# A change to a kernel

A Trainium2 kernel in raw Bass. Each change is traced through the code before it is run; then its result is given, and at the end why.

## The inputs

From the reference program:

~~~python
D_MODEL = 1024
BATCH = 1
SEQ = 256
DEPTH = 2
GRID_W = 64
CTX_LEN = 256
HEAD_DIM = 64
N_SLOTS = D_MODEL // HEAD_DIM
CONV_CH = D_MODEL // 2
CONV_W = 3
NA_HEADS = N_SLOTS // 2
NA_ROWS = 8
NA_COLS = 16
SWA_HEADS = N_SLOTS // 2
SWA_KV_HEADS = max(1, SWA_HEADS // 4)
SWA_WINDOW = 128
BLOCK = 128
DIFF_HEADS = N_SLOTS // 4
D_FF = 256 * math.ceil(8 * D_MODEL / 3 / 256)
N_EXPERTS = 8
TOP_K = 2
D_FF_EXPERT = D_FF // 2
ROPE_THETA = 10000.0
EPS = 1e-6
NEG = -1e30
N_EVEN = (DEPTH + 1) // 2
N_ODD = DEPTH // 2
NA_W = NA_HEADS * HEAD_DIM
EV_Q = 3 * CONV_CH + NA_W
EV_KV = 2 * NA_W
EV_OUT = CONV_CH + NA_W
C_Q = SWA_HEADS * HEAD_DIM
C_KV = SWA_KV_HEADS * HEAD_DIM
D_QK = DIFF_HEADS * 2 * HEAD_DIM
D_V = DIFF_HEADS * 2 * HEAD_DIM
OD_Q = C_Q + D_QK
OD_KV = 2 * C_KV + D_QK + D_V
OD_OUT = C_Q + D_V
NORM_EPS = 1e-6
D_FF_2 = 2816
CONV_CH_2 = 1024
CONV_WIDTH = 31
SSM_D_INNER = 1024
SSM_HEAD_DIM = 64
SSM_HEADS = SSM_D_INNER // SSM_HEAD_DIM
SSM_GROUPS = 2
def setup_inputs(seed=0):
    out = dict(first_inputs(seed))
    for name, value in second_inputs(seed + 1).items():
        if name != "x":
            out[name + "_2"] = value
    return out
def setup_inputs(seed=0):
    import zlib
    import numpy as np
    out = dict(_drawn_inputs(seed))
    spreads = {}
    factors = {'ev_q_g': 8.0,
     'ev_k_g': 8.0,
     'ev_rpb': 8.0,
     'od_cq_g': 8.0,
     'od_ck_g': 8.0,
     'od_sink': 8.0,
     'od_dq_g': 6.592,
     'od_dk_g': 3.808,
     'od_lam_q1': 2.892,
     'od_lam_k2': 4.086,
     'od_subln_g': 3.364,
     'conv_dw_b_2': 2.708,
     'conv_ln_b_2': 5.211,
     'ssm_conv_b_2': 3.173}
    for name, (base, spread) in spreads.items():
        noise = np.random.default_rng([zlib.crc32(name.encode()), seed]).standard_normal(out[name].shape)
        drawn = base * np.exp(spread * noise) if base else spread * noise
        out[name] = jnp.asarray(drawn.astype(out[name].dtype))
    for name, factor in factors.items():
        out[name] = (out[name] * factor).astype(out[name].dtype)
    return out
~~~

## The kernel

This version passes the check below. Parts that the changes do not touch are left out, as marked.

~~~python
from contextlib import ExitStack
import concourse.bass as bass
from concourse import mybir
import numpy as np
F32 = mybir.dt.float32
F32R = mybir.dt.float32r
ACT = mybir.ActivationFunctionType
ALU = mybir.AluOpType
AX = mybir.AxisListType
P = 128
TOK = 256
NT = TOK // P
D = 1024
KD = D // P
N = 512
# ... lines 16 to 21 left out
EXPERTS = 8
HYB = 4624
# ... lines 24 to 29 left out
        self.turn = None
        self.per = 0
    def at(self, ahead=0):
        if self.turn is None:
            return self.n + ahead
        return self.turn * self.per + (self.n + ahead)
# ... lines 36 to 51 left out
        self.eng, self.sem, self.plan, self.key, self.n = eng, sem, plan, key, 0
    def put(self, ins, name=None):
        ins.then_inc(self.sem, 1)
        self.n += 1
        for each in name if isinstance(name, tuple) else (name,):
            if each:
                self.plan["new"][each] = (self.key, self.n)
        return ins
    def link(self, ins, name=None):
        self.put(ins, name)
        self.eng.wait_ge(self.sem, self.n)
def constants():
    i = np.arange(P)
    ident = np.eye(P)
    upto = (i[:, None] <= i[None, :]) * 1.0
    after = (i[:, None] > i[None, :]) * 1.0
# ... lines 68 to 73 left out
    before = np.broadcast_to((e[None, :] < e[:, None]).reshape(1, -1) * 1.0, (P, EXPERTS * EXPERTS))
# ... lines 75 to 91 left out
    flat = lambda a: np.ascontiguousarray(np.asarray(a, np.float32).reshape(P, -1))
# ... lines 93 to 97 left out
def program(nc, a, out, plan):
# ... lines 99 to 102 left out
    def sem(name):
        if name not in sems:
            sems[name] = ctx.enter_context(nc.semaphore(name))
        return sems[name]
# ... lines 107 to 109 left out
    hc = sb("hc", [P, NT, D])
# ... lines 111 to 114 left out
    xhi = sb("xhi", [P, KD, TOK], F32R)
    xlo = sb("xlo", [P, KD, TOK], F32R)
    tmp = sb("tmp", [P, NT, D])
# ... lines 118 to 122 left out
    ident, upto, after = kb[:, 0:P], kb[:, P:2 * P], kb[:, 2 * P:3 * P]
    pick_lat, pick_ctx = kb[:, 3 * P:4 * P], kb[:, 4 * P:5 * P]
    before = kb[:, 5 * P:5 * P + 64]
    pick = kb[:, 5 * P + 64:5 * P + 66]
    from0, from1 = kb[:, 5 * P + 66:5 * P + 66 + TOK], kb[:, 5 * P + 67:5 * P + 67 + TOK]
# ... lines 128 to 130 left out
    mod1 = sb("mod1", [P, 4, KD, 2])
    scal1 = sb("scal1", [P, 2, KD, 2])
# ... lines 133 to 138 left out
    logits = sb("logits", [P, NT, EXPERTS])
    rank = sb("rank", [P, NT, EXPERTS])
    gate = sb("gate", [P, NT, EXPERTS])
    dtraw = sb("dtraw", [P, NT, SSM_H])
    ones = sb("ones", [P, P])
    top = sb("top", [P, NT, 8])
    cmp = sb("cmp", [P, EXPERTS * EXPERTS])
# ... lines 146 to 159 left out
    R_F = region("f", hhi=([P, FF // P, TOK], F32R), hlo=([P, FF // P, TOK], F32R), row=([P, 2, N], F32),
# ... lines 161 to 173 left out
    R_G2 = region("g2", p=([P, NT, HYB], F32), x2hi=([P, KD, TOK], F32R), x2lo=([P, KD, TOK], F32R))
    FT = FE // P
    R_M = region("m", hhi=([P, FT, TOK], F32R), hlo=([P, FT, TOK], F32R), xmhi=([P, NT, D], F32R),
# ... lines 177 to 185 left out
    psum = [ctx.enter_context(nc.psum_tensor(f"bank{i}", [P, N], F32)) for i in range(8)]
    G, U, O, T = psum[0:2], psum[2:4], psum[4:6], psum[6:8]
# ... lines 188 to 212 left out
    class Load:
        def __init__(self, eng):
            self.eng, self.r = eng, Count()
        def unit(self, src, kt, n):
            slot = self.r.n % RAWS
            if self.r.n >= RAWS:
                self.eng.wait_ge(sem("w_lo"), twice(self.r, 2 - 2 * RAWS))
            to = raw[slot][:, 0:3:2, 0:n] if kt == 2 else raw[slot][:, 0:kt, 0:n]
            self.eng.dma_start(to, src).then_inc(sem(f"raw_in{slot}"), 16)
            self.r.n += 1
        def after(self, name):
            if not plan["dry"]:
                key, n = old[name]
                self.eng.wait_ge(sem(f"{key}_done"), n)
# ... lines 227 to 229 left out
    class Split:
# ... lines 231 to 239 left out
        def half(self, j):
# ... lines 241 to 243 left out
            rows, n = 2, N
            if self.r.turn is None and self.r.n in self.shapes:
                rows, n = self.shapes[self.r.n][j], self.shapes[self.r.n][2]
# ... lines 247 to 260 left out
        def step(self, between=None):
            ahead = self.until is None or self.r.n < self.until
            if ahead:
                self.half(0)
            self.used.n += 1
            if between:
                self.eng.wait_ge(sem("w_used"), twice(self.used, 0))
                between()
            if ahead:
                self.half(1)
                self.r.n += 1
            if self.beside:
                self.beside(self.steps)
                self.steps += 1
        def last(self, work):
            self.used.n += 1
            work(lambda: self.eng.wait_ge(sem("w_used"), twice(self.used, 0)))
# ... lines 278 to 287 left out
    class Use:
        def __init__(self, eng):
# ... lines 290 to 296 stand in the diff
                if need:
                    need()
                tok = slice(t * P, t * P + P)
                for j, (b0, b1) in enumerate(((0, cut), (cut, kt))):
                    s = (2 * self.r.n + j) % 4
                    if t == 0:
                        self.eng.wait_ge(sem("w_lo"), twice(self.r, j + 1))
                    for k in range(b0, b1):
                        xk_h, xk_l = xh[:, k0 + k, tok], xl[:, k0 + k, tok]
                        w_h, w_l = whi[s][:, k - b0, 0:n], wlo[s][:, k - b0, 0:n]
                        nc.tensor.matmul(bank[:, 0:n], xk_h, w_h, start=start and k == 0, stop=False)
                        nc.tensor.matmul(bank[:, 0:n], xk_h, w_l, start=False, stop=False)
                        ins = nc.tensor.matmul(bank[:, 0:n], xk_l, w_h, start=False, stop=stop and k == kt - 1)
# ... lines 310 to 317 stand in the diff
                return self.tile_by_tile(xh, xl, k0, kt, n, banks, start, stop)
            cut = 1 if kt == 2 else 2
            for j, (b0, b1) in enumerate(((0, cut), (cut, kt))):
                s = (2 * self.r.n + j) % 4
                self.eng.wait_ge(sem("w_lo"), twice(self.r, j + 1))
                need = self.needs.pop(k0 + b0, None)
                if need:
                    need()
                for t, bank in enumerate(banks):
                    for k in range(b0, b1):
                        tok = slice(t * P, t * P + P)
                        xk_h, xk_l = xh[:, k0 + k, tok], xl[:, k0 + k, tok] if xl is not None else None
                        wk = k - b0
                        first = start and k == 0
                        last = stop and k == kt - 1
                        nc.tensor.matmul(bank[:, 0:n], xk_h, whi[s][:, wk, 0:n], start=first, stop=False)
                        ins = nc.tensor.matmul(bank[:, 0:n], xk_h, wlo[s][:, wk, 0:n], start=False,
                                               stop=last and xl is None)
                        if xl is not None:
                            ins = nc.tensor.matmul(bank[:, 0:n], xk_l, whi[s][:, wk, 0:n], start=False,
                                                   stop=last)
                ins.then_inc(sem("w_used"), 1)
            self.r.n += 1
        def tiles_apart(self, xh, xl, n, pairs, ready):
            for t in range(NT):
# ... lines 343 to 356 left out
                if t == 0:
                    ins.then_inc(sem("tile_out"), 1)
# ... lines 359 to 372 left out
    hhi, hlo = R_F["hhi"], R_F["hlo"]
# ... lines 374 to 399 left out
        for at, src in enumerate(units):
# ... lines 401 to 406 left out
    class Ffn:
# ... lines 408 to 411 left out
        def counts(self, per, pairs, ys):
# ... lines 413 to 416 left out
    class FfnPe(Ffn):
# ... lines 418 to 425 left out
        def pair(self, n, former, also=None, later=None):
# ... lines 427 to 440 left out
        def down(self, f, by_tile=False, also=None):
            ws = widths(f)
            last_tile = (len(ws) - 1) * 4
            for c, banks in enumerate((O, U)):
# ... lines 445 to 447 left out
                last = len(down_spans(f, c)) - 1
                for n, (k0, kt) in enumerate(down_spans(f, c)):
# ... lines 450 to 456 stand in the diff
                        self.turn_over(ws[-1])
                    if also:
                        also(c, n)
            self.ys.n += 2
    class FfnAct(Ffn):
        def turned_hi(self, n, tile):
            def work():
                self.eng.wait_ge(sem("turned"), self.pairs.at(0))
                if not isinstance(tile, int):
                    self.eng.wait_ge(sem("turned"), 1)
                for b in range(0, n, TOK):
                    k = min(2, (n - b) // P)
                    at = slice(tile + b // P, tile + b // P + k) if isinstance(tile, int) \
                        else bass.ds(tile + b // P, k)
                    ins = nc.scalar.activation(hhi[:, at, :].rearrange("p k t -> p (k t)"),
                                               T[b // TOK][:, 0:k * TOK], ACT.Copy)
                ins.then_inc(sem("turned_hi"), 1)
            return work
        def pair(self, n, former, tile, roots=None):
            def silu():
# ... lines 477 to 479 left out
                for t in range(NT):
                    ins = nc.scalar.activation(sg[:, t, 0:n], G[t][:, 0:n], ACT.Silu,
                                               scale=row_root(t) if self.raw else 1.0)
# ... lines 483 to 488 left out
        def down(self, f, post=None):
            ws = widths(f)
            last = len(spans(f // P)) - 1
# ... lines 492 to 499 left out
    class FfnDve(Ffn):
        def turned_lo(self, n, tile):
            def work():
                self.eng.wait_ge(sem("turned_hi"), self.pairs.at(0))
                for b in range(0, n, TOK):
                    k = min(2, (n - b) // P)
                    at = slice(tile + b // P, tile + b // P + k) if isinstance(tile, int) \
                        else bass.ds(tile + b // P, k)
                    flat = "p k t -> p (k t)"
                    ins = nc.vector.tensor_tensor(hlo[:, at, :].rearrange(flat), T[b // TOK][:, 0:k * TOK],
                                                  hhi[:, at, :].bitcast(F32).rearrange(flat), ALU.subtract)
                ins.then_inc(sem("turned_lo"), 1)
            return work
        def pair(self, n, former, tile, later=None, roots=None):
# ... lines 514 to 545 left out
                        def work(done):
                            nonlocal done_
                            done_ = done
                            post(c, banks, both)
# ... lines 550 to 574 left out
    class Engine:
        def __init__(self, eng, key):
            self.eng, self.key = eng, key
            self.chain = Chain(eng, sem(f"{key}_done"), plan, key)
            self.put, self.link = self.chain.put, self.chain.link
            self.outs = Count()
        def after(self, *names):
            for name in names:
                if plan["dry"]:
                    continue
                key, n = old[name]
                self.eng.wait_ge(sem(f"{key}_done"), n)
# ... lines 587 to 596 left out
    def project_pe(e, s, xs, cols_, tag, extra=None, order=None, by_tile=False):
        for i, (c, n) in enumerate(blocks(cols_, order)):
            if e.outs.n >= 3:
                e.eng.wait_ge(sem("out_done"), e.outs.n - 2)
            total = sum(k for _, _, k in xs)
            done = 0
            for xh, xl, k in xs:
# ... lines 604 to 610 stand in the diff
            e.outs.n += 1
            if extra:
                extra(i)
    def project_act(e, s, k, cols_, to, extra=None, post=None, order=None, scale=None, roots=None):
        narrow_units(s, k, cols_, order)
        for i, (c, n) in enumerate(blocks(cols_, order)):
            banks = (G, U, O)[e.outs.n % 3]
            def take():
                if post:
                    post(c // N, banks)
                    e.eng.sem_inc(sem("out_done"), 1)
                    return
                if roots and i == 0:
                    roots()
                for t in range(NT):
                    ins = nc.scalar.activation(to(t, c, n), banks[t][:, 0:n], ACT.Copy,
                                               scale=scale(t) if scale else 1.0)
                ins.then_inc(sem("out_done"), 1)
            for u in range(k // P // 4):
                if post and c + N >= cols_ and u == k // P // 4 - 1:
                    s.last(lambda done: post(1, banks, done))
                    e.eng.sem_inc(sem("out_done"), 1)
# ... lines 633 to 651 left out
    def rms_act(e, src, tag, *deps):
        for t in range(NT):
            e.after(*(tiled(dep, t) for dep in deps))
            e.put(nc.scalar.activation(tmp[:, t, :], src[:, t, :], ACT.Square, accum_out=ss[:, t:t + 1]),
                  f"{tag}:ss{t}")
# ... lines 657 to 667 left out
    xf = y[:, :, :].rearrange("p t d -> p (t d)").rearrange("p (k c) -> p k c", k=KD)
# ... lines 669 to 680 left out
    def norm_act(e, src, tag, scale, shift, *deps, between=None):
        banks = norm_banks(e, norm_kind(tag))
        if tag == "in_e0":
            e.after(*deps)
        else:
            rms_act(e, src, tag, *deps)
        if between:
            between()
        for k in range(KD):
            if k % 2 == 0:
                e.after(f"{tag}:xT{k // 2}")
            bank = banks[k // 2][:, (k % 2) * TOK:(k % 2) * TOK + TOK]
            bias = shift(k) if shift else 0.0
            e.put(nc.scalar.activation(xf[:, k, :], bank, ACT.Identity, bias=bias, scale=scale(k)),
                  f"{tag}:xf{k}")
# ... lines 696 to 702 left out
    def norm_dve(e, src, tag, to=None, between=None):
        hi, lo = to or (xhi, xlo)
# ... lines 705 to 716 left out
    def norm_pe(e, tag, *deps):
        banks = norm_banks(e, norm_kind(tag))
        e.after(*deps)
        for t in range(NT):
            e.after(f"{tag}:xn{t}")
            for b in range(4):
                for k in range(2):
                    c = k * TOK + t * P
                    kk = 2 * b + k
                    ins = nc.tensor.transpose(banks[b][:, c:c + P], tmp[:, t, kk * P:kk * P + P], ident)
                if t == NT - 1:
                    e.put(ins, f"{tag}:xT{b}")
# ... lines 729 to 731 left out
        pair = next(i for i in (2, 0, 1) if i not in taken and i != first)
        return (G, U, O)[pair], T
    def raw_pe(e, s, tag, of, posted):
        banks = turn_banks(e, tag, posted)
# ... lines 736 to 752 left out
        banks = turn_banks(e, tag, posted)
# ... lines 754 to 773 left out
        banks = turn_banks(e, tag, posted)
# ... lines 775 to 824 left out
        for n, (row, to) in enumerate(vec_sums(p)):
# ... lines 826 to 841 left out
        at = 0
# ... lines 843 to 882 left out
    GATES = (psum[6], psum[7])
# ... lines 884 to 892 left out
        e.eng.wait_ge(sem("out_done"), outs + c + 1)
# ... lines 894 to 903 left out
        e.eng.wait_ge(sem("out_done"), outs + c + 1)
# ... lines 905 to 913 left out
    def resid_dve(e, hh, tag, outs=None, banks=GATES):
        e.after(tag + ":gate")
        if outs is not None:
            e.eng.wait_ge(sem("out_done"), outs)
        else:
            e.link(nc.vector.tensor_copy(seed[:, 1:2], seed[:, 0:1]))
        for t in range(NT):
            for c in range(2):
                part = y[:, t, c * N:c * N + N]
                e.put(nc.vector.tensor_tensor(part, part, banks[c][:, :], ALU.mult))
            e.eng.wait_ge(e.chain.sem, e.chain.n)
            e.link(nc.vector.tensor_tensor(hh[:, t, :], hh[:, t, :], y[:, t, :], ALU.add),
                   (f"{tag}:h{t}", f"{tag}:h{t}0", f"{tag}:h{t}1", tag + ":h"))
# ... lines 927 to 990 left out
            e.eng.wait_ge(sem("out_done"), e.outs.n - 2)
        bank = (G, U, O)[e.outs.n % 3][0]
        for k0 in (0, 4):
# ... lines 994 to 1010 left out
                e.eng.wait_ge(sem("out_done"), 2)
# ... lines 1012 to 1017 left out
        e.eng.wait_ge(sem("out_done"), 4)
# ... lines 1019 to 1022 left out
            e.eng.wait_ge(sem("out_done"), e.outs.n - 1)
# ... lines 1024 to 1027 left out
        bank = (G, U, O)[e.outs.n % 3][0]
        part, c0 = c // 2, c * N % D
        to = {0: mr[0:4, c0:c0 + N], 1: mr[0:4, D + c0:D + c0 + N], 2: gates[0:4, 0, c0:c0 + N],
              3: late_rows[0:4, c0:c0 + N], 4: late_rows[0:4, D + c0:D + c0 + N],
              5: gates[0:4, 1, c0:c0 + N]}[part]
        def take():
            nc.scalar.activation(to, bank[0:4, :], ACT.Copy).then_inc(sem("out_done"), 1)
# ... lines 1035 to 1046 left out
        banks = norm_banks(e, "first")
        scale, shift = modulated(0, 0, 0)
# ... lines 1049 to 1057 left out
    def mod_columns_dve(e, i, gain, cols_, name, bank=None):
# ... lines 1059 to 1078 left out
        ks = slice(4 * half, 4 * half + 4)
# ... lines 1080 to 1087 left out
        flat = lambda ap: ap[:, 2 * b:2 * b + 2, :].rearrange("p k t -> p (k t)")
# ... lines 1089 to 1120 left out
    def cut_x(e, name, pairs, dep):
        for b in pairs:
            e.after(dep(b))
            cut_pair(e, name, b)
    prob = [tmp[:, i, 0:N] for i in range(2)]
    probT = [tmp[:, i, N:2 * N] for i in range(2)]
    SC, PT = psum[0:2], psum[2:4]
    ITEM = Count()
    def scores_of(it, i):
        bank, n, adds = SC[i % 2], it["n"], it["adds"]
        ins = nc.tensor.matmul(bank[:, 0:n], it["q"], it["k"], start=True, stop=not adds)
# ... lines 1132 to 1135 left out
        kt = it["n"] // P
# ... lines 1137 to 1145 left out
        last = len(items)
# ... lines 1147 to 1175 left out
        def take(i):
            e.eng.wait_ge(sem("prob_turned"), tb + i + 1)
            if i >= 2:
                e.eng.wait_ge(sem("out_ready"), tb + i - 1)
            n = items[i]["n"]
            nc.vector.tensor_copy(probT[i % 2][:, 0:n], PT[i % 2][:, 0:n]).then_inc(sem("probT_done"), 1)
# ... lines 1182 to 1202 left out
        last, place = len(items), odd_places(items)
# ... lines 1204 to 1226 left out
        e.eng.wait_ge(sem("out_done"), e.outs.n)
# ... lines 1228 to 1258 left out
        def take(i):
            u = place[i]
            e.eng.wait_ge(sem("prob_turned"), base + u + 1)
            if u >= 2:
                e.eng.wait_ge(sem("out_ready"), base + u - 1)
            nc.scalar.activation(probT[u % 2], PT[u % 2][:, :], ACT.Copy).then_inc(sem("probT_done"), 1)
# ... lines 1265 to 1283 left out
    def over(col_ap, heads, width):
        return col_ap.rearrange("p (h o) -> p h o", o=1).broadcast_to([P, heads, width])
# ... lines 1286 to 1346 left out
        both = p_e[:, st, t, 1536:2560].rearrange("p (a h d) -> p a h d", a=2, d=HD)
# ... lines 1348 to 1367 left out
                e.eng.wait_ge(sem("out_done"), outs)
# ... lines 1369 to 1384 left out
    def even_lat_act(e, i, outs):
# ... lines 1386 to 1391 left out
        if i in (6, 7):
            if i == 6:
                e.eng.wait_ge(sem("out_done"), outs + 3)
            even_squares_act(e, 0, i - 6)
    def even_ctx_act(e, i, outs):
        if i == 4:
            even_q_out(e, 0, T)
        if i == 6:
            e.eng.wait_ge(sem("out_done"), outs + 3)
# ... lines 1401 to 1417 left out
    def even_ctx_pe(e, i):
# ... lines 1419 to 1431 left out
        if i == 4:
            e.after("convT0", "qk_e:1")
            e.put(turn_pairs(T, rows_(1), 2048), "kT_ps1")
            e.eng.wait_ge(sem("out_done"), e.outs.n - 1)
# ... lines 1436 to 1463 left out
    def conv_tile_dve(e, st, b, to=None, gate=None):
        to = xf if to is None else to
        gate = tmp[:, :, N:2 * N] if gate is None else gate
# ... lines 1467 to 1508 left out
    lamv, sink, nsink, sinke, router, vtop = small.values()
# ... lines 1510 to 1515 left out
    OUT_BANKS = (T, G)
    def odd_out_pe(e, s, last_turn, last_out):
# ... lines 1518 to 1530 left out
        s.needs[6] = second_half
        s.unit(xhi, xlo, 4, 4, N, OUT_BANKS[0], False, True)
# ... lines 1533 to 1548 stand in the diff
            for t in range(NT):
                half = slice((hd % 2) * HD, (hd % 2) * HD + HD)
                kv = hd // 4
# ... lines 1552 to 1585 left out
        e.link(nc.vector.scalar_tensor_tensor(out=c, in0=c, scalar=lame[:, 0:1], in1=den[:, n - 1:n],
                                              op0=ALU.mult, op1=ALU.mult))
        own, other = rows4[(i - 1) % 4], rows4[i % 4]
        e.put(nc.vector.scalar_tensor_tensor(out=other, in0=other, scalar=c, in1=own,
                                             op0=ALU.mult, op1=ALU.add), f"merged{i}")
# ... lines 1591 to 1624 left out
    def odd_products_dve(e, t, parts):
# ... lines 1626 to 1635 left out
        e.eng.wait_ge(e.chain.sem, e.chain.n)
    def odd_keys_pool(e):
        quad = lambda ap: ap.rearrange("p (h a b c) -> p h a b c", a=2, b=2, c=16)
        e.after("lat keys out", "q_turned")
        for t in range(NT):
# ... lines 1641 to 1649 left out
            e.eng.wait_ge(e.chain.sem, e.chain.n)
# ... lines 1651 to 1655 left out
            e.eng.wait_ge(e.chain.sem, e.chain.n)
    def odd_turn_dve(e, t, hd, n):
        at = hd % 16 * HD
# ... lines 1659 to 1668 left out
    def odd_q_act(e, i, outs):
# ... lines 1670 to 1674 left out
        if i == 4:
            e.eng.wait_ge(sem("out_done"), outs + 2)
            for t in range(NT):
                e.put(nc.scalar.activation(sq[:, t, 0:OQ], pl[:, t, 0:OQ], ACT.Square), f"sq_q{t}")
    def odd_q_dve(e, s, i, outs):
# ... lines 1680 to 1684 left out
        if i == 4:
            e.after("odd tables")
            e.eng.wait_ge(sem("out_done"), outs + 2)
# ... lines 1688 to 1696 left out
    def odd_k_act(e, i, outs):
        if i == 0:
            plan["new"]["lat keys out"] = ("out", outs)
            e.eng.wait_ge(sem("out_done"), outs)
# ... lines 1701 to 1711 left out
            e.eng.wait_ge(sem("out_done"), outs + 2)
# ... lines 1713 to 1774 left out
    def odd_twins_pe(e):
        twins, _ = key_banks(e.outs.n)
        e.eng.wait_ge(sem("out_done"), e.outs.n)
# ... lines 1778 to 1792 left out
        twins, _ = key_banks(e.outs.n)
# ... lines 1794 to 1888 left out
        own, at = diff_other[half][:, t * 2 * P:t * 2 * P + 2 * P], 4 * half + 2 * t
# ... lines 1890 to 1919 left out
    mhi, mlo, xmhi, xmlo, ohi, olo, sel, selT, mask, kept, turn, order, slot_of, weight, share, ids = R_M.values()
    flatM = lambda ap: ap.rearrange("p k t -> p (k t)")
    pairs8 = lambda ap: ap.rearrange("p (e j) -> p e j", j=EXPERTS)
# ... lines 1923 to 1926 left out
    UNITS = [(2, 2, n) for n in widths(FE) for _ in range(PER_PAIR)] + \
        [(min(2, kt), max(0, kt - 2), N) for _ in range(2) for _, kt in EXPERT_SPANS]
    EXPERT_SHAPES = UNITS * EXPERTS
    def expert_shapes(s, ahead):
# ... lines 1931 to 1959 stand in the diff
        e.link(nc.vector.tensor_tensor(pairs8(cmp[:, :]), lj, le, ALU.is_gt))
        e.link(nc.vector.tensor_tensor(pairs8(cmp2[:, :]), lj, le, ALU.is_equal))
        e.link(nc.vector.tensor_tensor(cmp2[:, :], cmp2[:, :], before, ALU.mult))
        e.link(nc.vector.tensor_tensor(cmp[:, :], cmp[:, :], cmp2[:, :], ALU.add))
        e.link(nc.vector.tensor_reduce(to, pairs8(cmp[:, :]), AX.X, ALU.add))
    def picked_dve(e, of, to):
        e.link(nc.vector.tensor_tensor(pairs8(cmp[:, :]), pairs8(order[:, :]),
                                       of.rearrange("p (o j) -> p o j", o=1).broadcast_to([P, EXPERTS, EXPERTS]),
# ... lines 1968 to 1992 stand in the diff
        for t in range(NT):
# ... lines 1994 to 2000 stand in the diff
        e.link(nc.vector.tensor_scalar(vtop[:, 4:6], vtop[:, 2:4], 1.0, None, ALU.add))
        e.link(nc.vector.reciprocal(vtop[:, 4:6], vtop[:, 4:6]))
        e.link(nc.vector.tensor_tensor(vtop[:, 6:8], vtop[:, 4:6], vtop[:, 2:4], ALU.mult))
        for t in range(NT):
            e.link(nc.vector.tensor_scalar(gate[:, t, :], rank[:, t, :], 0.0, vtop[:, 4 + t:5 + t], ALU.is_equal,
                                           ALU.mult))
            e.link(nc.vector.tensor_scalar(cmp[:, 0:EXPERTS], rank[:, t, :], 1.0, vtop[:, 6 + t:7 + t],
                                           ALU.is_equal, ALU.mult))
            e.link(nc.vector.tensor_tensor(gate[:, t, :], gate[:, t, :], cmp[:, 0:EXPERTS], ALU.add))
# ... lines 2010 to 2019 stand in the diff
        n = wide(i) * P
        for t in range(NT):
# ... lines 2022 to 2024 left out
        banks = G
# ... lines 2026 to 2036 left out
        for banks, rows in ((G, xmhi), (T, xmlo)):
# ... lines 2038 to 2044 left out
    def gather_act(e, i, r):
        w = wide(i)
        e.after(f"moe_ps{i}{r}")
        for banks, x_ in ((G, xhi), (T, xlo)):
            for j in range(w):
                k0, ks = 4 * r + 2 * j, 4 // w
                e.put(nc.scalar.activation(x_[:, k0:k0 + ks, 0:w * P],
                                           banks[j][:, :].rearrange("p (k t) -> p k t", k=ks), ACT.Copy), f"moe_x{i}{r}")
    def select_act(e, i):
        e.after(f"sel_ps{i}")
        for j in range(wide(i)):
            bank = G[j]
# ... lines 2057 to 2060 left out
    def scatter_pe(e, i):
        w = wide(i)
        e.after(f"selT{i}")
        for c in range(2):
            for t in range(NT):
                bank = sum_banks(i)[c][t]
                for j in range(w):
                    for part in (ohi, olo):
                        first = j == 0 and part is ohi and i == DENSE
                        last = j == w - 1 and part is olo and i == EXPERTS - 1
# ... lines 2071 to 2073 left out
    def experts_pe(e, f):
# ... lines 2075 to 2085 left out
        for i in range(EXPERTS):
# ... lines 2087 to 2108 left out
            for c, banks in enumerate((O, U)):
# ... lines 2110 to 2112 left out
                for u, (k0, kt) in enumerate(EXPERT_SPANS):
                    if c == 0:
                        e.eng.wait_ge(sem("turned_lo"), f.pairs.at(0 if k0 + kt > last_tile else -1))
# ... lines 2116 to 2137 left out
    def experts_act(e, f):
        s = f.s
        def turned_hi(i, n, tile):
            def work():
                e.eng.wait_ge(sem("turned"), f.pairs.at(0))
                for hi_, _, bank in turned_views(i, n, tile):
                    ins = nc.scalar.activation(hi_, bank, ACT.Copy)
                ins.then_inc(sem("turned_hi"), 1)
# ... lines 2146 to 2180 left out
    def experts_dve(e, f):
        s = f.s
        def turned_lo(i, n, tile):
            def work():
                e.eng.wait_ge(sem("turned_hi"), f.pairs.at(0))
                for hi_, lo_, bank in turned_views(i, n, tile):
                    ins = nc.vector.tensor_tensor(lo_, bank, hi_.bitcast(F32), ALU.subtract)
# ... lines 2188 to 2193 stand in the diff
            former = None
            for j, n in enumerate(widths(FE)):
# ... lines 2196 to 2240 left out
        e.eng.wait_ge(e.chain.sem, e.chain.n)
    def post_act(e, s, tag):
# ... lines 2243 to 2246 left out
        def post(c, banks, done=None):
            if done:
                s.tiles_out += 1
                e.eng.wait_ge(sem("tile_out"), s.tiles_out)
# ... lines 2251 to 2262 left out
        def post(c, banks, done=None):
# ... lines 2264 to 2282 left out
        e.link(nc.vector.scalar_tensor_tensor(out=h[:, t, part], in0=y[:, t, part], scalar=ss[:, t:t + 1],
                                              in1=h[:, t, part], op0=ALU.mult, op1=ALU.add),
               (f"{tag}:h{t}{half}", tag + ":h"))
# ... lines 2286 to 2330 left out
        k, at = (PE_TILES[1], i) if i < 8 else (PE_TILES[0], i - 10)
        return [(k, j) for j in range(TAPS_A_STEP * at, TAPS_A_STEP * at + TAPS_A_STEP) if 0 <= j < TAPS]
    def early_conv_act(e, i, outs):
        if i in (4, 5):
            e.eng.wait_ge(sem("out_done"), outs + 2)
# ... lines 2336 to 2372 left out
        e.eng.wait_ge(sem("out_done"), e.outs.n)
# ... lines 2374 to 2401 left out
    def conv_taps_dve(e):
        for group in DVE_TILES:
            e.after(f"hpad{group[-1] // 2}")
            for j in range(TAPS):
                for k in group:
# ... lines 2407 to 2410 left out
                    else:
                        e.eng.wait_ge(e.chain.sem, e.chain.n - len(group) + 1)
# ... lines 2413 to 2416 left out
    def early_conv_dve(e, i, outs, taps):
        if i in (6, 8):
# ... lines 2419 to 2421 left out
            e.eng.wait_ge(sem("out_done"), outs + 3 + half)
# ... lines 2423 to 2476 left out
        for _ in taps:
# ... lines 2478 to 2520 left out
    def early_ssm_act(e):
        e.after("dt abs")
        e.link(nc.scalar.activation(ABS, ABS, ACT.Exp, scale=-1.0))
        e.link(nc.scalar.activation(ABS, ABS, ACT.Ln, bias=onec[:, 0:1]))
        e.link(nc.scalar.activation(srow2[:, 1, :], srow2[:, 1, :], ACT.Exp), "a exp")
        e.eng.wait_ge(sem("out_done"), e.outs.n)
# ... lines 2527 to 2568 left out
    def hyb_conf_pe(e, s, c, k0):
        banks = (G, U, O)[(e.outs.n + c) % 3]
        s.unit(xhi, xlo, k0, 4, N, banks, k0 == 0, False)
    def hyb_ssm_pe(e, s):
        follow(e, s, "ssm")
        for c in range(2):
# ... lines 2575 to 2581 stand in the diff
    def hyb_out_act(e, s, post):
        s.step()
        first, second = ((G, U, O)[(e.outs.n + c) % 3] for c in range(2))
        def take():
            post(0, first)
            e.eng.sem_inc(sem("out_done"), 1)
# ... lines 2588 to 2591 left out
        e.eng.sem_inc(sem("out_done"), 1)
# ... lines 2593 to 2601 left out
    def ssm_pe(e, s):
# ... lines 2603 to 2623 left out
        def diagonal(i):
            c, quad_ = i // 4, i % 4
            bank = psum[4 + 2 * c + quad_ // 2]
# ... lines 2627 to 2667 left out
        e.link(nc.vector.scalar_tensor_tensor(out=DT.rearrange("p t h -> p (t h)"), in0=DT.rearrange("p t h -> p (t h)"),
                                              scalar=0.0, in1=ABS.rearrange("p t h -> p (t h)"),
                                              op0=ALU.max, op1=ALU.add))
        e.link(nc.vector.tensor_scalar(srow2[:, 1, :], srow2[:, 1, :], -1.0, None, ALU.mult))
        e.link(nc.vector.tensor_tensor(ADT, DT, a_step(srow2[:, 1, :]), ALU.mult), "adt")
    def conv4_dve(e, rows_):
        e.after("gpad")
        for j in range(4):
            for b in rows_:
# ... lines 2677 to 2680 left out
                else:
                    e.eng.wait_ge(e.chain.sem, e.chain.n - len(rows_) + 1)
# ... lines 2683 to 2982 left out
    with ctx:
# ... lines 2984 to 3072 left out
        def _(act):
# ... lines 3074 to 3105 left out
            if on(3):
                act.sem_inc(sem("out_done"), 2)
# ... lines 3108 to 3113 left out
                expert_shapes(s, 4)
                for half in range(2):
                    s.step()
# ... lines 3117 to 3123 stand in the diff
                roots = lambda tag: lambda: e.after(f"{tag}:root0", f"{tag}:root1")
                raw_act(e, s, "a0", "res_m", lambda k: gain_b2(0, 0)[:, k:k + 1], None)
# ... lines 3126 to 3151 left out
        def _(dve):
# ... lines 3153 to 3168 left out
            e.eng.wait_ge(sem("out_done"), e.outs.n)
# ... lines 3170 to 3203 left out
            if on(3):
# ... lines 3205 to 3207 left out
                    project_dve(e, s, D, n, order=OD_ORDER[st])
                s.with_(None)
# ... lines 3210 to 3222 stand in the diff
            if on(5):
                roots = lambda tag: lambda: e.after(f"{tag}:root0", f"{tag}:root1")
# ... lines 3225 to 3253 left out
        def _(pe):
# ... lines 3255 to 3274 left out
            e.eng.wait_ge(sem("out_done"), e.outs.n)
            for st in range(2):
# ... lines 3277 to 3279 left out
                e.eng.wait_ge(sem("out_done"), e.outs.n)
# ... lines 3281 to 3286 left out
            if on(2):
                e.eng.wait_ge(sem("out_done"), e.outs.n)
# ... lines 3289 to 3292 left out
            if on(3):
                e.outs.n += 2
                e.after("in_o0:xe1")
                for st, n in enumerate((OW, OW - OQ)):
# ... lines 3297 to 3305 left out
                            IN_O1.turn_pe(e, i - 2)
                    project_pe(e, s, [(xhi, xlo, KD)], n, f"in_o{st}", also, OD_ORDER[st])
# ... lines 3308 to 3314 stand in the diff
            if on(5):
                raw_pe(e, s, "a0", "res_m", None)
# ... lines 3317 to 3324 left out
            if on(6):
# ... lines 3326 to 3330 left out
                e.eng.wait_ge(sem("out_done"), e.outs.n)
                attn_pe(e, ATT0[4], A_ITEMS, lambda e, i: e.after(f"raw{i // 8 - 2}") if i % 8 == 0 and i >= 16
                        else None, "dilqk2", "dilqk5", "masks", "qa last zeros",
                        turn=lambda e, i: dil_before_turn_pe(e, i), aside=lambda e, i: dil_aside_pe(e, i),
# ... lines 3335 to 3338 left out
def kernel(**inputs):
# ... lines 3340 to 3343 left out
    rows, width = TOK // 64, 64
# ... lines 3345 to 3363 left out
~~~

## The check

Each version is built for the chip and then run in the instruction-level simulator with its race detector on. The run must end, and the outputs must be finite and agree with the reference within bounds. A version can fail by a data race, a semaphore race, a deadlock, NaN or inf, wrong values, a read of memory that it has not written, or a refusal by the build. The simulator fills memory that was never written with NaN and refuses most reads of bytes that still belong to an earlier tile. The race detector takes semaphore waits and drains, with what follows from them, as order. Queue order serves between TensorE's matmuls and transposes, except in the row-tile case below; on another engine it does not order a compute instruction's write after an earlier compute instruction's read, whatever the distance. It also counts as data races, when nothing orders them, two engines on one PSUM bank and 32-partition quadrant, reads included; two matmuls from different row tiles of one tiling mode into one bank and quadrant; and two Pool instructions in which different Q7 cores both read or both write the same 16 partitions, the cores being counted from each operand's start partition. A wait on an engine's compute instruction covers its earlier compute instructions. Most reads of SBUF or PSUM bytes last written under another tensor's name are refused, padding included.

## Change 1, to the kernel above

~~~diff
--- before.py
+++ after.py
@@ -290,7 +290,7 @@
             self.eng, self.r = eng, Count()
             self.needs = {}
             self.tiles_out = 0
-        def tile_by_tile(self, xh, xl, k0, kt, n, banks, start, stop, mark=False):
+        def tile_by_tile(self, xh, xl, k0, kt, n, banks, start, stop, mark=None):
             cut = 1 if kt == 2 else 2
             for t, bank in enumerate(banks):
                 need = self.needs.pop((t, k0), None)
@@ -310,8 +310,7 @@
                     if t == len(banks) - 1:
                         ins.then_inc(sem("w_used"), 1)
                 if mark and t == 0:
-                    ins.then_inc(sem("tile_out"), 1)
-                    self.tiles_out += 1
+                    ins.then_inc(sem(mark), 1)
             self.r.n += 1
         def unit(self, xh, xl, k0, kt, n, banks, start, stop):
             if (0, k0) in self.needs:
@@ -450,7 +449,7 @@
                     if c == 0:
                         self.eng.wait_ge(sem("turned_lo"), self.pairs.at(0 if k0 + kt > last_tile else -1))
                     if by_tile and c and n == last:
-                        self.s.tile_by_tile(hhi, hlo, k0, kt, N, banks, False, True, True)
+                        self.s.tile_by_tile(hhi, hlo, k0, kt, N, banks, False, True, "tile_out")
                         continue
                     self.s.unit(hhi, hlo, k0, kt, N, banks, n == 0, n == last)
                     if c == 0 and n == 0:
@@ -604,7 +603,7 @@
                 for k0 in range(0, k, 4):
                     banks = (G, U, O)[e.outs.n % 3]
                     if by_tile and c + N >= cols_ and done + 4 == total:
-                        s.tile_by_tile(xh, xl, k0, 4, n, banks, done == 0, True, True)
+                        s.tile_by_tile(xh, xl, k0, 4, n, banks, done == 0, True, "tile_out")
                     else:
                         s.unit(xh, xl, k0, 4, n, banks, done == 0, done + 4 == total)
                     done += 4
@@ -1533,16 +1532,38 @@
     def odd_resid_pe(e, s):
         loaded(e, "gates1")
         resid_pe(e, "res_o", None, 0, banks=U)
-        s.unit(xhi, xlo, 4, 4, N, OUT_BANKS[1], False, True)
+        s.tile_by_tile(xhi, xlo, 4, 4, N, OUT_BANKS[1], False, True, "odd_tile")
         e.outs.n += 2
     def odd_out_act(e, s):
-        for c, banks in enumerate(OUT_BANKS):
-            def take():
-                for t in range(NT):
-                    ins = nc.scalar.activation(y[:, t, c * N:c * N + N], banks[t][:, :], ACT.Copy)
-                ins.then_inc(sem("out_done"), 1)
-            s.step(take)
+        def take():
+            for t in range(NT):
+                ins = nc.scalar.activation(y[:, t, 0:N], OUT_BANKS[0][t][:, :], ACT.Copy)
+            ins.then_inc(sem("out_done"), 2)
+        s.step(take)
+        e.after("res_o:gate")
+        e.put(nc.scalar.activation(hc[:, 0, 0:N], U[1][:, :], ACT.Copy), "res_o:gate1")
+        s.step()
         e.outs.n += 2
+    def odd_resid_dve(e, s):
+        e.outs.n += 2
+        def work(done):
+            e.after("res_o:gate")
+            e.eng.wait_ge(sem("out_done"), e.outs.n)
+            for t in range(NT):
+                e.put(nc.vector.tensor_tensor(y[:, t, 0:N], y[:, t, 0:N], U[0][:, :], ALU.mult))
+            e.eng.wait_ge(e.chain.sem, e.chain.n)
+            for t in range(NT):
+                e.put(nc.vector.tensor_tensor(h[:, t, 0:N], h[:, t, 0:N], y[:, t, 0:N], ALU.add))
+            e.after("res_o:gate1")
+            for t in range(NT):
+                if t == 0:
+                    e.eng.wait_ge(sem("odd_tile"), 1)
+                else:
+                    done()
+                e.link(nc.vector.tensor_tensor(y[:, t, N:2 * N], OUT_BANKS[1][t][:, :], hc[:, 0, 0:N], ALU.mult))
+                e.link(nc.vector.tensor_tensor(h[:, t, N:2 * N], h[:, t, N:2 * N], y[:, t, N:2 * N], ALU.add),
+                       (f"res_o:h{t}", "res_o:h"))
+        s.last(work)
     def window_items():
         items = []
         for hd in range(8):
@@ -1931,29 +1952,52 @@
         for i, shape in enumerate(EXPERT_SHAPES):
             s.shapes[s.used.n + ahead + i] = shape
         s.until = s.used.n + ahead
+    MOE_TURN = (O, T)
+    MOE_ROWS = (U, T)
+    moe_scale = lambda k: (scal1[:, 1, k, 0:1], mod1[:, 2, k, 0:1])
+    moe_x = lambda t, k: (xf[:, k, t * P:t * P + P], MOE_TURN[t][k // 4][:, k % 4 * P:k % 4 * P + P])
+    def moe_norm_act(e):
+        rms_act(e, h, "moe", "res_o:h")
+        for t in range(NT):
+            e.after(f"moe:xT{t}0")
+            for k in range(4):
+                to, bank = moe_x(t, k)
+                scale, shift = moe_scale(k)
+                e.put(nc.scalar.activation(to, bank, ACT.Identity, bias=shift, scale=scale), f"moe:xf{t}{k}")
     def moe_norm_dve(e):
         for t in range(NT):
             e.after(f"moe:root{t}")
             e.put(nc.vector.tensor_scalar(tmp[:, t, :], h[:, t, :], ss[:, t:t + 1], None, ALU.mult), f"moe:xn{t}")
+            e.after(f"moe:xT{t}1")
+            for k in range(4, KD):
+                to, bank = moe_x(t, k)
+                scale, shift = moe_scale(k)
+                e.put(nc.vector.tensor_scalar(to, bank, scale, shift, ALU.mult, ALU.add), f"moe:xf{t}{k}")
     def router_pe(e):
-        for k in range(KD):
-            e.after(f"moe:xf{k}")
-            for t in range(NT):
+        for t in range(NT):
+            e.after(f"moe:xn{t}")
+            for k in range(KD):
+                ins = nc.tensor.transpose(moe_x(t, k)[1], tmp[:, t, k * P:k * P + P], ident)
+                if k % 4 == 3:
+                    e.put(ins, f"moe:xT{t}{k // 4}")
+            ks = [k for pair in zip(range(4), range(4, KD)) for k in pair]
+            for k in ks:
+                e.after(f"moe:xf{t}{k}")
                 ins = nc.tensor.matmul(G[t][:, 0:EXPERTS], xf[:, k, t * P:t * P + P],
-                                       router[:, k * EXPERTS:(k + 1) * EXPERTS], start=k == 0, stop=k == KD - 1)
-        e.put(ins, "logits")
+                                       router[:, k * EXPERTS:(k + 1) * EXPERTS], start=k == ks[0], stop=k == ks[-1])
+            e.put(ins, f"logits{t}")
+        at = lambda i: O[i // 2][:, 64 + 8 * i:72 + 8 * i]
         for t in range(NT):
             for k in range(KD):
-                ins = nc.tensor.transpose((T, U)[t][k // 4][:, k % 4 * P:k % 4 * P + P], xf[:, k, t * P:t * P + P],
+                ins = nc.tensor.transpose(MOE_ROWS[t][k // 4][:, k % 4 * P:k % 4 * P + P], xf[:, k, t * P:t * P + P],
                                           ident)
             e.put(ins, f"rows_ps{t}")
-        e.after("masks_moe", "ones")
-        at = lambda i: O[0][:, 64 + 8 * i:72 + 8 * i]
-        nc.tensor.matmul(at(0), upto, mask[:, 0, :], start=True, stop=True)
-        nc.tensor.matmul(at(1), upto, mask[:, 1, :], start=True, stop=False)
-        nc.tensor.matmul(at(1), ones[:, :], mask[:, 0, :], start=False, stop=True)
-        nc.tensor.matmul(at(2), ones[:, :], mask[:, 0, :], start=True, stop=False)
-        e.put(nc.tensor.matmul(at(2), ones[:, :], mask[:, 1, :], start=False, stop=True), "counts")
+            e.after(f"mask{t}", "ones")
+            ins = nc.tensor.matmul(at(0), ones[:, :], mask[:, t, :], start=t == 0, stop=t == NT - 1)
+        e.put(ins, "counts")
+        nc.tensor.matmul(at(2), upto, mask[:, 0, :], start=True, stop=True)
+        nc.tensor.matmul(at(3), upto, mask[:, 1, :], start=True, stop=False)
+        e.put(nc.tensor.matmul(at(3), ones[:, :], mask[:, 0, :], start=False, stop=True), "places")
     def ranks_dve(e, of, to):
         lj = of.rearrange("p (o j) -> p o j", o=1).broadcast_to([P, EXPERTS, EXPERTS])
         le = over(of, EXPERTS, EXPERTS)
@@ -1968,25 +2012,36 @@
                                        ALU.mult))
         e.link(nc.vector.tensor_reduce(to, pairs8(cmp[:, :]), AX.X, ALU.add))
     def router_dve(e):
-        e.after("logits")
-        for t in range(NT):
+        for t in range(NT):
+            e.after(f"logits{t}")
             e.link(nc.vector.tensor_copy(logits[:, t, :], G[t][:, 0:EXPERTS]))
-        for t in range(NT):
             ranks_dve(e, logits[:, t, :], rank[:, t, :])
-            e.link(nc.vector.tensor_scalar(mask[:, t, :], rank[:, t, :], 1.5, None, ALU.is_lt), "masks_moe")
+            e.link(nc.vector.tensor_scalar(mask[:, t, :], rank[:, t, :], 1.5, None, ALU.is_lt), f"mask{t}")
+        e.link(nc.vector.tensor_scalar(kept[:, 1, :], from0[:, 0:EXPERTS], -1.0, EXPERTS - 1.0, ALU.mult, ALU.add))
         for t in range(NT):
             e.link(nc.vector.max(top[:, t, :], logits[:, t, :]))
             e.link(nc.vector.tensor_tensor(vtop[:, t:t + 1], top[:, t, 1:2], top[:, t, 0:1], ALU.subtract), "gap")
         e.after("counts")
-        e.link(nc.vector.tensor_copy(kept[:, 0, :], O[0][:, 80:88]))
-        ranks_dve(e, kept[:, 0, :], turn[:, :])
+        e.link(nc.vector.scalar_tensor_tensor(out=kept[:, 0, :], in0=O[0][:, 64:72], scalar=float(EXPERTS),
+                                              in1=kept[:, 1, :], op0=ALU.mult, op1=ALU.add))
+        e.link(nc.vector.tensor_tensor(pairs8(cmp[:, :]),
+                                       kept[:, 0, :].rearrange("p (o j) -> p o j", o=1).broadcast_to([P, EXPERTS, EXPERTS]),
+                                       over(kept[:, 0, :], EXPERTS, EXPERTS), ALU.is_gt))
+        e.link(nc.vector.tensor_reduce(turn[:, :], pairs8(cmp[:, :]), AX.X, ALU.add))
         e.link(nc.vector.tensor_tensor(pairs8(order[:, :]), over(from0[:, 0:EXPERTS], EXPERTS, EXPERTS),
                                        turn[:, :].rearrange("p (o j) -> p o j", o=1)
                                        .broadcast_to([P, EXPERTS, EXPERTS]), ALU.is_equal))
         picked_dve(e, from0[:, 0:EXPERTS], kept[:, 1, :])
         e.link(nc.vector.tensor_copy(ids[:, :], kept[:, 1, :]), "expert ids")
-        for t in range(NT):
-            e.link(nc.vector.tensor_tensor(mask[:, t, :], mask[:, t, :], O[0][:, 64 + 8 * t:72 + 8 * t], ALU.mult))
+        flat = lambda ap, b: ap[:, 2 * b:2 * b + 2, :].rearrange("p k t -> p (k t)")
+        for b in range(4):
+            e.after(f"moe_c:hi{b}")
+            e.put(nc.vector.tensor_tensor(flat(xlo, b), flat(xf, b), flat(xhi, b).bitcast(F32), ALU.subtract),
+                  (f"moe_c:x{b}", "moe_c:x"))
+    def places_dve(e):
+        e.after("places")
+        for t in range(NT):
+            e.link(nc.vector.tensor_tensor(mask[:, t, :], mask[:, t, :], O[1][:, 80 + 8 * t:88 + 8 * t], ALU.mult))
             picked_dve(e, mask[:, t, :], slot_of[:, t, :])
         gates_dve(e)
     def rows_dve(e):
@@ -1994,7 +2049,7 @@
             e.after(f"rows_hi{t}")
             for b in range(2):
                 rows = slice(b * N, b * N + N)
-                e.put(nc.vector.tensor_tensor(xmlo[:, t, rows], (T, U)[t][b][:, :], xmhi[:, t, rows].bitcast(F32),
+                e.put(nc.vector.tensor_tensor(xmlo[:, t, rows], MOE_ROWS[t][b][:, :], xmhi[:, t, rows].bitcast(F32),
                                               ALU.subtract), "rows_lo")
     def gates_dve(e):
         e.after("gap exp")
@@ -2010,10 +2065,14 @@
             picked_dve(e, gate[:, t, :], weight[:, t, :])
         e.put(nc.vector.tensor_copy(seed[:, 1:2], seed[:, 0:1]), "weights0")
     def router_act(e):
+        flat = lambda ap, b: ap[:, 2 * b:2 * b + 2, :].rearrange("p k t -> p (k t)")
+        for b in range(4):
+            e.after(f"moe:xf1{2 * b + 1}")
+            e.put(nc.scalar.activation(flat(xhi, b), flat(xf, b), ACT.Copy), f"moe_c:hi{b}")
         for t in range(NT):
             e.after(f"rows_ps{t}")
             for b in range(2):
-                e.put(nc.scalar.activation(xmhi[:, t, b * N:b * N + N], (T, U)[t][b][:, :], ACT.Copy), f"rows_hi{t}")
+                e.put(nc.scalar.activation(xmhi[:, t, b * N:b * N + N], MOE_ROWS[t][b][:, :], ACT.Copy), f"rows_hi{t}")
         e.after("gap")
         e.link(nc.scalar.activation(vtop[:, 2:4], vtop[:, 0:2], ACT.Exp), "gap exp")
     def select_dve(e, i):
@@ -2188,6 +2247,7 @@
                 ins.then_inc(sem("turned_lo"), 1)
             return work
         s.first()
+        places_dve(e)
         rows_dve(e)
         for i in range(EXPERTS):
             w = wide(i)
@@ -2575,7 +2635,7 @@
             banks = (G, U, O)[e.outs.n % 3]
             s.unit(R_G2["x2hi"], R_G2["x2lo"], 0, 4, N, banks, False, False)
             if c:
-                s.tile_by_tile(R_G2["x2hi"], R_G2["x2lo"], 4, 4, N, banks, False, True, True)
+                s.tile_by_tile(R_G2["x2hi"], R_G2["x2lo"], 4, 4, N, banks, False, True, "tile_out")
             else:
                 s.unit(R_G2["x2hi"], R_G2["x2lo"], 4, 4, N, banks, False, True)
             e.outs.n += 1
@@ -3117,7 +3177,7 @@
                     diff_turn_act(e, half)
                 odd_out_act(e, s)
             if on(4):
-                norm_act(e, h, "moe", lambda k: scal1[:, 1, k, 0:1], lambda k: mod1[:, 2, k, 0:1], "res_o:h")
+                moe_norm_act(e)
                 router_act(e)
                 experts_act(e, f)
             if on(5):
@@ -3210,13 +3270,10 @@
                 odd_attn_dve(e, ATT0[2], O_ITEMS)
                 expert_shapes(s, 4)
                 diff_out_dve(e, s, ATT0[2])
-                for _ in range(2):
-                    s.step()
-                e.outs.n += 2
-                resid_dve(e, h, "res_o", e.outs.n, banks=U)
+                s.step()
+                odd_resid_dve(e, s)
             if on(4):
                 moe_norm_dve(e)
-                cut_x(e, "moe_c", range(4), lambda b: f"moe:xf{2 * b + 1}")
                 router_dve(e)
                 experts_dve(e, f)
                 resid_dve(e, h, "res_m", banks=(psum[0], psum[6]))
@@ -3308,7 +3365,6 @@
                 odd_attn_pe(e, s, ATT0[2], O_ITEMS, "ckT", "band")
                 odd_resid_pe(e, s)
             if on(4):
-                norm_pe(e, "moe")
                 router_pe(e)
                 experts_pe(e, f)
                 resid_pe(e, "res_m", None, 1, banks=(psum[0], psum[6]))
~~~

### Trace

1. The hunks in order.
- `tile_by_tile`: `mark` becomes a semaphore name, and `self.tiles_out += 1` on the PE side goes. The callers in `down`, `project_pe` and `hyb_ssm_pe` pass `"tile_out"`.
- `odd_resid_pe`: the last unit runs by tile into G, with new semaphore `odd_tile`.
- `odd_out_act`: one take over T, `out_done` by 2, then U[1] copied to `hc[:, 0, 0:N]` as `res_o:gate1`. New `odd_resid_dve`.
- MoE norm: per tile, banks O and T, split between ACT (k 0 to 3) and DVE (k 4 to 7).
- `router_pe`: transposes, logits in G, rows in U and T, counts in O[0], places in O[1].
- `router_dve`: a new sort key, and xlo cut here. `places_dve` is moved into `experts_dve`.
- `rows_dve` and `router_act`: `MOE_ROWS`; ACT cuts xhi.
- The three engine bodies follow suit, and `norm_pe(e, "moe")` goes.

2. `odd_tile`. For t=0 the j loop runs both halves, and `if t == len(banks) - 1: ins.then_inc(sem("w_used"), 1)` is skipped. The last matmul into G[0] then increments `odd_tile` to 1. For t=1 each half increments `w_used`, two in all, as `unit` did. DVE waits `odd_tile >= 1`, reads G[0] (psum 0) while PE writes G[1] (psum 1), then `done()` waits for the full `w_used`. The banks differ, and matmuls complete in program order.

3. Does the Split count still agree? `expert_shapes(s, 4)` sets `until = used.n + 4`. On ACT there are two printed steps, then two in `odd_out_act`, four in all. With r two ahead of used, two steps load and the third and fourth find `r.n == until` and load nothing. On DVE the two former last steps become `s.step()` plus `s.last`, which adds only to `used`. The skipped load is one that the fourth step would not have made. The counters agree.

4. Deadlock at `e.after("res_o:gate")` on ACT: the second step has already run `half(1)` for the last unit, so its weights are split before ACT waits. PE issues the gate after the unit on OUT_BANKS[0], whose `w_used` ACT has already seen. DVE's third step likewise precedes its gate wait. No cycle.

5. `out_done` by 2. ACT increments it only when T is copied, so DVE's wait on `e.outs.n` covers both y halves 0:N. The count no longer proves that G is read. The next writer of G is the logits matmul, behind `moe:xf0k`, behind `moe:xn0`, behind the linked DVE reads of G; so G is covered. The Trainium skill gives increments of 1 as usual for compute semaphores; an increment of 2 on an activation is a small build risk, and no printed line refuses it.

6. Gates. PE writes U[0] and U[1]; DVE reads psum 2 and ACT reads psum 3, which are different banks. DVE reads `hc` after `res_o:gate1`. The adds on `h[:, t, 0:N]` are only put, but the later link that names `res_o:h{t}` covers earlier DVE work. The lines that would show a later reader of `hc` are left out; the printed residuals after this point use h.

7. MoE norm. For t=0, PE waits `moe:xn0`, then transposes k 0-3 into O[0] (psum 4) and k 4-7 into O[1] (psum 5). ACT reads O[0] after `moe:xT00`, while PE may be writing O[1]; DVE reads O[1] after `moe:xT01`. For t=1 the banks are psum 6 and 7. Earlier readers of O and T on ACT precede `moe:root`, and on DVE precede xn, so that chain covers them. xf aliases y: k 0-3 is y[:, 0, :] and k 4-7 is y[:, 1, :]. All of DVE's y reads come before xn. `scal1` and `mod1` on DVE are [P, 1] fp32 pointers, and DVE follows Pool's root.

8. Order of matmuls: `ks` = 0,4,1,5,2,6,3,7, with start at 0 and stop at 7. G[0] is read by DVE after `logits0` while PE works on G[1] or other banks. `mask0` comes from DVE after `logits0`. DVE issues all of `moe_norm_dve`, xn1 and xf14 to xf17 included, before `router_dve`; PE needs `mask0` only after both logits. So no circle forms.

9. Rows and counts. t=0 rows go to psum 2 and 3, whose gate reads preceded xn0. Then `at(0)` = O[0][64:72] with start. t=1 rows go to psum 6 and 7, after every xf1k has read them, then `at(0)` accumulates with start False. Nothing else starts a group in O[0] between. `at(2)` = O[1][80:88] and `at(3)` = O[1][88:96]; the start for `at(3)` clears the bank's bits, not data, as the Trainium skill's PSUM page states, and `at(2)` is already complete. `places_dve` reads `80 + 8 * t`, which matches. DVE reads O[0] after `counts` while PE writes only O[1].

10. Values. kept[1] = 7 - e and key = 8·count + 7 - e, all distinct, with a lower e winning a tie. `is_gt` with j innermost counts keys above e. The old code counted ties where j < e. The order is the same. kept[1] is written by a link before it is read, and is overwritten by `picked_dve` only after the linked read.

11. Cut of xhi and xlo. For b=2 ACT waits `moe:xf15`, which covers xf14 and all earlier DVE xf of tile 0; for b=0, xf11 covers ACT's own. PE's last xhi read ended before DVE's `done()`. DVE subtracts after `moe_c:hi{b}`. ACT waits for nothing from DVE here beyond the norm, so DVE's wait is met.

12. Moved places. `s.first()` now precedes places and gates on DVE. `expert ids` is already linked earlier, so expert loads need not wait on the moved places. Mask is rewritten after `places`, when PE has finished its reads. O[1] is read before any down matmul, since those wait for `turned_lo`, later on DVE. U as a rows bank is drained by `rows_dve`, in the same position after `s.first()` as before; the PE wait for it lies in left-out lines, and `rows_lo` still ends after both tiles. A left-out wait on a removed name such as `moe:xf{k}` cannot be checked.

13. The riskiest new access is PE's transposes into O and T. It closes with `e.after(f"moe:xn{t}")`, which follows every earlier ACT and DVE read. No fault was found in printed lines. The forecast is that the version passes, with residual risk in `hc` and the left-out waits.

Verdict before the run: it passes the check (chance of passing: 77 in 100).

### Result

The version passed the check. It also gave the right result on a Trainium2 chip.

## Why change 1 passed

A near version failed with a data race:

~~~text
PsumBankConflict: PSUM bank conflict (core 0): DVE READ(bank4) and the earlier PE WRITE(bank4) both use PSUM bank 4, partitions 0-31, and nothing orders them: the earlier instruction is PE instruction #4069 and engine DVE is only synchronized with PE instructions through #4066.
Prior Instruction I-15730 :  PE Matmult out=[dt.float32@bank4_set+72:[[512, 128], [1, 8]]] in=[dt.float32@m_mask_set:[[16, 128], [1, 8]], dt.float32@ones_set:[[128, 128], [1, 128]]] start_tensor_calc=False stop_tensor_calc=True tile_size=(128, 128) tile_position=(0, 0)  update:S[pe_done]++1
[cut]
~~~

From that version to this one:

~~~diff
--- before.py
+++ after.py
@@ -1987,5 +1987,5 @@
                                        router[:, k * EXPERTS:(k + 1) * EXPERTS], start=k == ks[0], stop=k == ks[-1])
             e.put(ins, f"logits{t}")
-        at = lambda i: O[0][:, 64 + 8 * i:72 + 8 * i]
+        at = lambda i: O[i // 2][:, 64 + 8 * i:72 + 8 * i]
         for t in range(NT):
             for k in range(KD):
@@ -1994,9 +1994,9 @@
             e.put(ins, f"rows_ps{t}")
             e.after(f"mask{t}", "ones")
-            ins = nc.tensor.matmul(at(2), ones[:, :], mask[:, t, :], start=t == 0, stop=t == NT - 1)
+            ins = nc.tensor.matmul(at(0), ones[:, :], mask[:, t, :], start=t == 0, stop=t == NT - 1)
         e.put(ins, "counts")
-        nc.tensor.matmul(at(0), upto, mask[:, 0, :], start=True, stop=True)
-        nc.tensor.matmul(at(1), upto, mask[:, 1, :], start=True, stop=False)
-        e.put(nc.tensor.matmul(at(1), ones[:, :], mask[:, 0, :], start=False, stop=True), "places")
+        nc.tensor.matmul(at(2), upto, mask[:, 0, :], start=True, stop=True)
+        nc.tensor.matmul(at(3), upto, mask[:, 1, :], start=True, stop=False)
+        e.put(nc.tensor.matmul(at(3), ones[:, :], mask[:, 0, :], start=False, stop=True), "places")
     def ranks_dve(e, of, to):
         lj = of.rearrange("p (o j) -> p o j", o=1).broadcast_to([P, EXPERTS, EXPERTS])
@@ -2023,5 +2023,5 @@
             e.link(nc.vector.tensor_tensor(vtop[:, t:t + 1], top[:, t, 1:2], top[:, t, 0:1], ALU.subtract), "gap")
         e.after("counts")
-        e.link(nc.vector.scalar_tensor_tensor(out=kept[:, 0, :], in0=O[0][:, 80:88], scalar=float(EXPERTS),
+        e.link(nc.vector.scalar_tensor_tensor(out=kept[:, 0, :], in0=O[0][:, 64:72], scalar=float(EXPERTS),
                                               in1=kept[:, 1, :], op0=ALU.mult, op1=ALU.add))
         e.link(nc.vector.tensor_tensor(pairs8(cmp[:, :]),
@@ -2042,5 +2042,5 @@
         e.after("places")
         for t in range(NT):
-            e.link(nc.vector.tensor_tensor(mask[:, t, :], mask[:, t, :], O[0][:, 64 + 8 * t:72 + 8 * t], ALU.mult))
+            e.link(nc.vector.tensor_tensor(mask[:, t, :], mask[:, t, :], O[1][:, 80 + 8 * t:88 + 8 * t], ALU.mult))
             picked_dve(e, mask[:, t, :], slot_of[:, t, :])
         gates_dve(e)
~~~

The place that could break is `e.after("counts")` on DVE. `e.put(ins, "counts")` stands on the second accumulating matmul, and three more matmuls follow it on PE with no wait for DVE's read. In this version `at = lambda i: O[i // 2][:, 64 + 8 * i:72 + 8 * i]` puts the counts at O[0][64:72] (bank 4) and the later groups at O[1][80:88] and O[1][88:96] (bank 5), so DVE's read of O[0] shares no bank with them.

The near version kept all three groups in O[0]. Its message names the write `bank4_set+72`, at(1) there, by PE #4069, while DVE was synchronized through #4066: three matmuls later, the one that carries "places". Columns 72:80 against the read 80:88 are disjoint, but that does not help: the message counts bank 4 and partitions 0-31, and the Trainium skill's PSUM page likewise says to guard by bank and quadrant, not address.

The kernel before the change also had all groups in O[0], but put "counts" on the last matmul, so DVE's read followed them all. O[1] is free for the places: `mask1` follows DVE's last norm read of it, and `places_dve` reads it after "places".

The trace in hindsight. The forecast was right. Step 9 decided it: counts in O[0], then "PE writes only O[1]" while DVE reads, with `80 + 8 * t` matching at(2) and at(3). That is exactly what the near version's message tests, though step 13 ranked the transposes into O and T as riskier.

Step 12 is false in one detail: `rows_dve` is not "in the same position after `s.first()` as before"; `places_dve(e)` now stands between them.

Step 3 assumed the split runs two units ahead, and step 6 (`hc`), step 7 (earlier readers of O and T) and step 12 (PE's wait on the rows bank) leaned on left-out lines. The pass settles the points of steps 6, 7 and 12, and the doubt in step 5 about an increment of 2, for this version.

To carry over. When a completion mark is moved ahead of later matmuls so that another engine can read early, and PE does not wait for that read before them, check that those later matmuls write a different PSUM bank (or quadrant) from the one being read; disjoint columns are not enough.
